# L2 and output norms of the delta-rule heads: four head sums gathered on four partitions, one reciprocal root per group, broadcast back by TensorE

A Trainium2 kernel in raw Bass, reviewed for correctness before it was run.

## The reference

~~~python
import jax, jax.numpy as jnp
from jax import lax
import numpy as np
D_MODEL = 1024
BATCH = 1
SEQ = 1024
DEPTH = 1
DEC_BATCH = 8
DEC_SEQ = 4
PAST_LEN = 8192
PAGE_SIZE = 128
CONV_WIDTH = D_MODEL // 2
CONV_GROUPS = 4
CONV_K = 3
DN_HEADS = 4
DN_HEAD_DIM = D_MODEL // 8
DN_WIDTH = DN_HEADS * DN_HEAD_DIM
DN_CONV_K = 4
DN_CHUNK = 64
PEER_HEADS = 8
PEER_NKEYS = 128
PEER_TOPK = 16
PEER_QDIM = 128
PEER_HALF = PEER_QDIM // 2
PEER_EXPERTS = PEER_NKEYS * PEER_NKEYS
PEER_BLOCK = 256
EPS = 1e-6
SPLIT_SIZES = (CONV_WIDTH, CONV_WIDTH, CONV_WIDTH, 3 * DN_WIDTH, DN_WIDTH, DN_HEADS, DN_HEADS, 2 * D_MODEL)
IN_WIDTH = 3 * CONV_WIDTH + 4 * DN_WIDTH + 2 * DN_HEADS + 2 * D_MODEL
kernel_name = "hybrid_conv_deltanet_peer_step"
def rmsnorm(x, g):
    xf = x.astype(jnp.float32)
    y = xf * lax.rsqrt(jnp.mean(xf * xf, axis=-1, keepdims=True) + EPS) * g.astype(jnp.float32)
    return y.astype(x.dtype)
def l2norm(x):
    return x * lax.rsqrt(jnp.sum(x * x, axis=-1, keepdims=True) + EPS)
def causal_conv(x, buf, w):
    T = x.shape[1]
    K = w.shape[0]
    xp = jnp.concatenate([buf.astype(x.dtype), x], axis=1)
    y = w[0] * xp[:, 0:T]
    for j in range(1, K):
        y = y + w[j] * xp[:, j:j + T]
    return y, xp[:, -(K - 1):]
def gated_delta_chunked(q, k, v, g, beta, s0):
    Bsz, T, H, dk = q.shape
    dv = v.shape[-1]
    C = DN_CHUNK
    n_chunks = -(-T // C)
    pad = n_chunks * C - T
    def prep(a):
        a = jnp.pad(a, [(0, 0), (0, pad)] + [(0, 0)] * (a.ndim - 2))
        a = a.reshape((Bsz, n_chunks, C) + a.shape[2:])
        return jnp.moveaxis(a, 3, 1)
    q, k, v, g, beta = prep(q), prep(k), prep(v), prep(g), prep(beta)
    G = jnp.cumsum(g, axis=-1)
    idx = jnp.arange(C)
    strict = idx[:, None] > idx[None, :]
    causal = idx[:, None] >= idx[None, :]
    diff = G[..., :, None] - G[..., None, :]
    decay = jnp.exp(jnp.where(causal, diff, -jnp.inf))
    kk = jnp.einsum('bhncd,bhnsd->bhncs', k, k)
    m = jnp.where(strict, kk * decay * beta[..., :, None], 0.0)
    a_mat = m + jnp.eye(C, dtype=m.dtype)
    rhs = jnp.concatenate([v * beta[..., None], k * (beta * jnp.exp(G))[..., None]], axis=-1)
    sol = lax.linalg.triangular_solve(a_mat, rhs, left_side=True, lower=True, unit_diagonal=True)
    u, w = sol[..., :dv], sol[..., dv:]
    qk = jnp.einsum('bhncd,bhnsd->bhncs', q, k) * decay
    q_dec = q * jnp.exp(G)[..., None]
    k_dec = k * jnp.exp(G[..., -1:] - G)[..., None]
    g_last = jnp.exp(G[..., -1])
    def step(S, xs):
        u_c, w_c, qk_c, qd_c, kd_c, gl_c = xs
        v_new = u_c - jnp.einsum('bhcd,bhde->bhce', w_c, S)
        o = jnp.einsum('bhcd,bhde->bhce', qd_c, S) + jnp.einsum('bhcs,bhse->bhce', qk_c, v_new)
        S = S * gl_c[..., None, None] + jnp.einsum('bhcd,bhce->bhde', kd_c, v_new)
        return S, o
    xs = tuple(jnp.moveaxis(a, 2, 0) for a in (u, w, qk, q_dec, k_dec, g_last))
    S, o = lax.scan(step, s0, xs)
    o = jnp.transpose(o, (1, 0, 3, 2, 4)).reshape(Bsz, n_chunks * C, H, dv)[:, :T]
    return o, S
def peer(xn, w_query, sub_keys, expert_u, expert_v):
    shape = xn.shape
    xf = xn.reshape(-1, D_MODEL)
    n = xf.shape[0]
    nb = -(-n // PEER_BLOCK)
    xf = jnp.pad(xf, ((0, nb * PEER_BLOCK - n), (0, 0))).reshape(nb, PEER_BLOCK, D_MODEL)
    def block(xb):
        q = (xb @ w_query).reshape(PEER_BLOCK, PEER_HEADS, 2, PEER_HALF)
        s = jnp.einsum('bhpd,phnd->bhpn', q, sub_keys).astype(jnp.float32)
        top_s, top_i = lax.top_k(s, PEER_TOPK)
        cand = top_s[:, :, 0, :, None] + top_s[:, :, 1, None, :]
        best_s, best_j = lax.top_k(cand.reshape(PEER_BLOCK, PEER_HEADS, PEER_TOPK * PEER_TOPK), PEER_TOPK)
        e1 = jnp.take_along_axis(top_i[:, :, 0, :], best_j // PEER_TOPK, axis=-1)
        e2 = jnp.take_along_axis(top_i[:, :, 1, :], best_j % PEER_TOPK, axis=-1)
        eid = e1 * PEER_NKEYS + e2
        gate = jax.nn.softmax(best_s, axis=-1)
        u_sel = expert_u[eid]
        act = jax.nn.gelu(jnp.einsum('bd,bhkd->bhk', xb, u_sel).astype(jnp.float32), approximate=False)
        v_sel = expert_v[eid]
        return jnp.einsum('bhk,bhkd->bd', (gate * act).astype(xb.dtype), v_sel)
    out = lax.map(block, xf)
    return out.reshape(-1, D_MODEL)[:n].reshape(shape)
def decoder_layer(x, buf_a, buf_qkv, s0, g_norm_mix, w_in, w_conv_a, w_conv_qkv, a_log, dt_bias,
                  g_dn_norm, w_out_a, w_out_dn, w_o, g_norm_ffn, w_query, sub_keys, expert_u, expert_v):
    Bsz, T, _ = x.shape
    xn = rmsnorm(x, g_norm_mix)
    proj = xn @ w_in
    offs = [int(o) for o in np.cumsum(SPLIT_SIZES)[:-1]]
    b_c, c_c, h_c, qkv, z, a_raw, b_raw, gates = jnp.split(proj, offs, axis=-1)
    conv_out, new_buf_a = causal_conv(c_c * h_c, buf_a, w_conv_a)
    y_a = (b_c * conv_out) @ w_out_a
    qkv_c, new_buf_qkv = causal_conv(qkv, buf_qkv, w_conv_qkv)
    qkv_c = jax.nn.silu(qkv_c).astype(jnp.float32)
    q, k, v = jnp.split(qkv_c, 3, axis=-1)
    q = l2norm(q.reshape(Bsz, T, DN_HEADS, DN_HEAD_DIM)) * (DN_HEAD_DIM ** -0.5)
    k = l2norm(k.reshape(Bsz, T, DN_HEADS, DN_HEAD_DIM))
    v = v.reshape(Bsz, T, DN_HEADS, DN_HEAD_DIM)
    g = -jnp.exp(a_log.astype(jnp.float32)) * jax.nn.softplus(a_raw.astype(jnp.float32) + dt_bias.astype(jnp.float32))
    beta = jax.nn.sigmoid(b_raw.astype(jnp.float32))
    o, s_new = gated_delta_chunked(q, k, v, g, beta, s0.astype(jnp.float32))
    zf = z.astype(jnp.float32).reshape(Bsz, T, DN_HEADS, DN_HEAD_DIM)
    o = o * lax.rsqrt(jnp.mean(o * o, axis=-1, keepdims=True) + EPS) * g_dn_norm.astype(jnp.float32) * jax.nn.silu(zf)
    y_b = o.reshape(Bsz, T, DN_WIDTH).astype(x.dtype) @ w_out_dn
    gate_a, gate_b = jnp.split(jax.nn.sigmoid(gates), 2, axis=-1)
    h = x + (gate_a * y_a + gate_b * y_b) @ w_o
    h = h + peer(rmsnorm(h, g_norm_ffn), w_query, sub_keys, expert_u, expert_v)
    return h, new_buf_a, new_buf_qkv, s_new.astype(x.dtype)
def trunk(x, bufs_a, bufs_qkv, states, weights, g_norm_final):
    new_a, new_qkv, new_s = [], [], []
    for l in range(DEPTH):
        x, a, c, s = decoder_layer(x, bufs_a[l], bufs_qkv[l], states[l], *[w[l] for w in weights])
        new_a.append(a)
        new_qkv.append(c)
        new_s.append(s)
    return rmsnorm(x, g_norm_final), jnp.stack(new_a), jnp.stack(new_qkv), jnp.stack(new_s)
def setup_inputs(seed: int = 0) -> dict:
    key = jax.random.key(seed)
    ks = jax.random.split(key, 24)
    f32 = jnp.float32
    nrm = lambda k, shp, s: jax.random.normal(k, shp, f32) * s
    return {
        "x_prompt": nrm(ks[0], (BATCH, SEQ, D_MODEL), 1.0),
        "x_sample": nrm(ks[1], (DEC_BATCH, DEC_SEQ, D_MODEL), 1.0),
        "state_conv_a": nrm(ks[2], (DEPTH, DEC_BATCH, CONV_K - 1, CONV_WIDTH), 1.0),
        "state_conv_qkv": nrm(ks[3], (DEPTH, DEC_BATCH, DN_CONV_K - 1, 3 * DN_WIDTH), 1.0),
        "state_delta": nrm(ks[4], (DEPTH, DEC_BATCH, DN_HEADS, DN_HEAD_DIM, DN_HEAD_DIM), 0.3),
        "g_norm_mix": 1.0 + nrm(ks[5], (DEPTH, D_MODEL), 0.02),
        "w_in": nrm(ks[6], (DEPTH, D_MODEL, IN_WIDTH), D_MODEL ** -0.5),
        "w_conv_a": nrm(ks[7], (DEPTH, CONV_K, CONV_WIDTH), CONV_K ** -0.5),
        "w_conv_qkv": nrm(ks[8], (DEPTH, DN_CONV_K, 3 * DN_WIDTH), DN_CONV_K ** -0.5),
        "a_log": jnp.log(jax.random.uniform(ks[9], (DEPTH, DN_HEADS), f32, 1.0, 16.0)),
        "dt_bias": nrm(ks[10], (DEPTH, DN_HEADS), 0.1),
        "g_dn_norm": 1.0 + nrm(ks[11], (DEPTH, DN_HEAD_DIM), 0.02),
        "w_out_a": nrm(ks[12], (DEPTH, CONV_WIDTH, D_MODEL), CONV_WIDTH ** -0.5),
        "w_out_dn": nrm(ks[13], (DEPTH, DN_WIDTH, D_MODEL), DN_WIDTH ** -0.5),
        "w_o": nrm(ks[14], (DEPTH, D_MODEL, D_MODEL), D_MODEL ** -0.5),
        "g_norm_ffn": 1.0 + nrm(ks[15], (DEPTH, D_MODEL), 0.02),
        "w_query": nrm(ks[16], (DEPTH, D_MODEL, PEER_HEADS * PEER_QDIM), D_MODEL ** -0.5),
        "sub_keys": nrm(ks[17], (DEPTH, 2, PEER_HEADS, PEER_NKEYS, PEER_HALF), PEER_HALF ** -0.5),
        "expert_u": nrm(ks[18], (DEPTH, PEER_EXPERTS, D_MODEL), D_MODEL ** -0.5),
        "expert_v": nrm(ks[19], (DEPTH, PEER_EXPERTS, D_MODEL), 0.5),
        "g_norm_final": 1.0 + nrm(ks[20], (D_MODEL,), 0.02),
    }
def reference(x_prompt, x_sample, state_conv_a, state_conv_qkv, state_delta, g_norm_mix, w_in,
              w_conv_a, w_conv_qkv, a_log, dt_bias, g_dn_norm, w_out_a, w_out_dn, w_o, g_norm_ffn,
              w_query, sub_keys, expert_u, expert_v, g_norm_final):
    weights = (g_norm_mix, w_in, w_conv_a, w_conv_qkv, a_log, dt_bias, g_dn_norm, w_out_a, w_out_dn,
               w_o, g_norm_ffn, w_query, sub_keys, expert_u, expert_v)
    bp = x_prompt.shape[0]
    dt = x_prompt.dtype
    zero_a = jnp.zeros((DEPTH, bp, CONV_K - 1, CONV_WIDTH), dt)
    zero_qkv = jnp.zeros((DEPTH, bp, DN_CONV_K - 1, 3 * DN_WIDTH), dt)
    zero_s = jnp.zeros((DEPTH, bp, DN_HEADS, DN_HEAD_DIM, DN_HEAD_DIM), dt)
    y_prompt, conv_a_p, conv_qkv_p, delta_p = trunk(x_prompt, zero_a, zero_qkv, zero_s, weights, g_norm_final)
    y_sample, conv_a_s, conv_qkv_s, delta_s = trunk(x_sample, state_conv_a, state_conv_qkv, state_delta,
                                                    weights, g_norm_final)
    return (y_prompt, y_sample, conv_a_p, conv_qkv_p, delta_p, conv_a_s, conv_qkv_s, delta_s)
_drawn_inputs = setup_inputs
def setup_inputs(seed=0):
    import zlib
    import numpy as np
    out = dict(_drawn_inputs(seed))
    spreads = {}
    factors = {'dt_bias': 2.712, 'g_dn_norm': 3.359, 'g_norm_final': 2.947}
    for name, (base, spread) in spreads.items():
        noise = np.random.default_rng([zlib.crc32(name.encode()), seed]).standard_normal(out[name].shape)
        drawn = base * np.exp(spread * noise) if base else spread * noise
        out[name] = __import__('jax').numpy.asarray(drawn.astype(out[name].dtype))
    for name, factor in factors.items():
        out[name] = (out[name] * factor).astype(out[name].dtype)
    return out
~~~

## The kernel before

This version passed the check below.

Parts that the change does not touch are left out, as marked.

~~~python
from contextlib import ExitStack
import numpy as np
import concourse.bass as bass
from concourse import mybir
F32 = mybir.dt.float32
F32R = mybir.dt.float32r
BF16 = mybir.dt.bfloat16
F16 = mybir.dt.float16
U32 = mybir.dt.uint32
ALU = mybir.AluOpType
ACT = mybir.ActivationFunctionType
AX = mybir.AxisListType
ds = bass.ds
P = 128
D = 1024
KD = D // P
SEQ = 1024
NSEQ, SLEN = 8, 4
TS = NSEQ * SLEN
T = SEQ + TS
TH = T // 3
NT = SEQ // P
H = 4
NQ = 3 * H
EPS = 1e-6
NEG = -1e30
HP = 8
TOPK = 16
NKEYS = 128
PAIRS = HP * TOPK
CAND = [(0, 1, 16), (1, 1, 8), (2, 2, 5), (4, 4, 3), (8, 8, 1)]
ROW_LEN = [cols for _, rows, cols in CAND for _ in range(rows)]
ROW_START = [sum(ROW_LEN[:i]) for i in range(TOPK)]
NCAND = sum(ROW_LEN)
B_QKV, B_AB, B_G, B_Z, B_CONV, B_Y, B_O, B_WQ, NBLK = 0, 12, 13, 29, 33, 45, 53, 61, 69
GE = 4
NG = NKEYS // GE
EARLY = 2
LATE = GE - EARLY
NE = NG * EARLY
SEL_E, WM_E = 4, 2
E0 = SEL_E * (SEQ // P + 1)
GSCALE = 2.0 ** 15
WT = 48
WS = 8
NWB = T // WT
S_MIX, S_FFN, S_FIN, S_CQ, S_CA, S_DN, S_ALOG, S_DT, NSMALL = 0, 8, 16, 24, 72, 84, 85, 86, 88
HQ, HA = 3, 2
PADQ, PADA = HQ + SEQ + NSEQ * (SLEN + HQ), HA + SEQ + NSEQ * (SLEN + HA)
def constants():
# ... lines 51 to 54 left out
    def rows(x):
        return np.concatenate([x, np.zeros((P - TS, x.shape[1]))])
    def level(row, col, l):
        return (row >> (l + 1) == col >> (l + 1)) & (row >> l != col >> l) & (col > row)
    parts = {"ident": lo == hi, "ones": np.ones((P, P)),
             "iota16": np.tile(np.arange(TOPK)[None], (P, 1)),
             "start16": np.tile(np.array(ROW_START)[None], (P, 1)),
# ... lines 62 to 70 left out
    parts["seqcol"] = np.tile(seq.reshape(1, -1), (P, 1))
# ... lines 72 to 78 left out
CONSTANTS, CONST_AT = constants()
NCST = CONSTANTS.shape[1]
# ... lines 81 to 86 left out
def program(nc, xT, wall, small, keys, cst, histq, hista, s_in, u_blk, v_blk,
            yT, convq_out, conva_out, sp_out, ss_out, w_dram, q_dram, act_dram, g_dram):
    with ExitStack() as ctx:
        def sem(name):
            return ctx.enter_context(nc.semaphore(name))
        BASE = -(-nc.sbuf_base // 64) * 64
        arena = ctx.enter_context(nc.sbuf_tensor("arena", [P, (229344 - BASE) // 4 - 8], F32))
# ... lines 94 to 97 left out
        ROW = 4 * T
        XH = at(0, "XH", [P, KD, T], F32R)
        XL = at(8 * ROW, "XL", [P, KD, T], F32R)
        ring = 16 * ROW
        RAW = at(ring, "RAW", [P, 2, D])
        WH = at(ring + 8192, "WH", [P, 2, D], F32R)
        WL = at(ring + 16384, "WL", [P, 2, D], F32R)
        c0 = ring + 24576
        C = at(c0, "C", [P, NCST])
        SW = at(c0 + 4 * NCST, "SW", [P, NSMALL])
# ... lines 108 to 110 left out
        HID = at(r1, "HID", [P, KD, T])
# ... lines 112 to 114 left out
        xt = at(r3 + 3 * ROW, "xt", [P, 2, T])
        QKV = at(r2, "QKV", [P, NQ, T])
        pad = at(r1, "pad", [P, 2, PADQ])
        cy = at(r1 + 8 * PADQ, "cy", [P, 2, PADQ])
        hist = at(r1 + 16 * PADQ, "hist", [P, NQ, NSEQ, HQ])
        new_q = at(r1 + 16 * PADQ + 4 * NQ * 24, "new_q", [P, NQ, NSEQ + 1, HQ])
        ab = at(r3 + 4 * ROW, "ab", [H, 4, T])
        betaT = at(r4, "betaT", [H, T])
        sq2 = at(r1, "sq2", [P, 2, T])
        rn2 = at(r1 + 2 * ROW, "rn2", [P, 2, T])
        DN1 = at(r1, "DN1", [P, 16, 512])
        DN2 = at(r3 + 4 * ROW, "DN2", [P, 8, 512])
        S = at(r4 + ROW, "S", [P, H, P])
        SS = at(r3 + 4 * ROW, "SS", [P, NSEQ, H, P])
        kbgm = at(r1 + 12 * 2048, "kbgm", [P, H, NSEQ, TS])
        qdm = at(r1 + 14 * 2048, "qdm", [P, H, NSEQ, TS])
        gbt = at(r4 + ROW + 2112, "gbt", [P, 2, 8])
        gsc = at(r4 + ROW + 2048, "gsc", [P, 2, 4])
        ekd = at(r4 + ROW + 2080, "ekd", [P, 2, 4])
# ... lines 134 to 136 left out
        OH = at(r3, "OH", [P, H, T], F32R)
        OL = at(r3 + 4 * ROW, "OL", [P, H, T], F32R)
        BH = at(r2, "BH", [P, H, T], F32R)
        BL = at(r2 + 4 * ROW, "BL", [P, H, T], F32R)
# ... lines 141 to 148 left out
        KEYS = at(r2, "KEYS", [P, HP, 2 * NKEYS])
# ... lines 150 to 179 left out
        IOTA = at(oh0, "IOTA", [P, NKEYS, WS], F16)
        HOT1 = at(oh0 + 2048, "HOT1", [P, 2, NKEYS, WS], F16)
        HOT2 = at(oh0 + 6144, "HOT2", [P, 2, NKEYS, WS], F16)
        HOTG = at(oh0 + 10240, "HOTG", [P, 2, 2, NKEYS, WS], F16)
        as0 = oh0 + 10240 + 8192 + 64
        assert o[0] <= as0
        AS = at(as0, "AS", [P, EARLY, T])
# ... lines 187 to 189 left out
        EG = at(c0 + 4 * late, "EG", [P, 4, T], F16)
        AH = at(r2, "AH", [P, GE, T], F32R)
        AL = at(r2 + 4 * ROW, "AL", [P, GE, T], F32R)
        AF = at(r2 + 4 * ROW, "AF", [P, GE, T])
        VRAW = at(r2 + 8 * ROW, "VRAW", [P, 4, GE * P])
        VH = at(r2 + 8 * ROW + 8192, "VH", [P, 2, GE * P], F32R)
        VL = at(r2 + 8 * ROW + 12288, "VL", [P, 2, GE * P], F32R)
        GW = at(r2 + 8 * ROW + 16384, "GW", [P, T, GE])
        assert r2 + 12 * ROW + 16384 <= as0
        PS = ctx.enter_context(nc.psum_tensor("PS", [P, 8, 512], F32))
        def const(name, rows=P):
            a, n = CONST_AT[name]
            return C[0:rows, a:a + n]
        def thirds(ap):
            return ap.rearrange("p (a b) -> p a b", a=3)
        def pset(s, rows=P):
            return PS[0:rows, 3 * s:3 * s + 3, 0:TH]
        in_c, in_w, in_x = sem("in_c"), sem("in_w"), [sem(f"in_x{k}") for k in range(KD // 2)]
# ... lines 208 to 231 left out
        rms_sems = {n: {k: sem(f"{n}_{k}") for k in ("sq", "mm", "rn", "ln")} for n in ("na", "nb", "nc")}
        def rms_act(act, src, r, sq, rows=None, loads=None):
            for k in range(KD):
                if loads is not None and k % 2 == 0:
# ... lines 236 to 238 left out
                if k >= 2:
                    act.wait_ge(r["mm"], k - 1)
                act.activation(sq[:, k % 2, :], src[:, k, :], ACT.Square).then_inc(r["sq"], 1)
            act.wait_ge(r["mm"], KD)
            act.activation(thirds(rn[:, :]), pset(0), ACT.Ln, scale=1.0 / D, bias=EPS).then_inc(r["ln"], 1)
            act.wait_ge(r["ln"], 1)
            act.activation(rn[:, :], rn[:, :], ACT.Exp, scale=-0.5).then_inc(r["rn"], 1)
        def rms_pe(pe, r, sq):
            for k in range(KD):
                pe.wait_ge(r["sq"], k + 1)
                for t in range(3):
                    mm = pe.matmul(PS[:, t, 0:TH], const("ones"), sq[:, k % 2, t * TH:t * TH + TH],
                                   start=k == 0, stop=k == KD - 1)
                mm.then_inc(r["mm"], 1)
        xt_done, xh_done, xl_done = sem("xt_done"), sem("xh_done"), sem("xl_done")
        def norm_act(act, base):
            for k in range(KD):
                act.wait_ge(xt_done, base + k + 1)
                act.activation(XH[:, k, :], xt[:, k % 2, :], ACT.Copy).then_inc(xh_done, 1)
        hist_in, hist_a_in, state_in = sem("hist_in"), sem("hist_a_in"), sem("state_in")
        free_q, evac_q, hist_set, conv_q, silu_q, newq_set = (sem(n) for n in (
            "free_q", "evac_q", "hist_set", "conv_q", "silu_q", "newq_set"))
        out_q, out_a, out_s = sem("out_q"), sem("out_a"), sem("out_s")
        out_y = [sem("out_y0"), sem("out_y1")]
        ab_a, ab_v, ab_p, ab_t = sem("ab_a"), sem("ab_v"), sem("ab_p"), sem("ab_t")
        l2_sq, l2_mm, l2_ln, l2_rn, l2_done = (sem(n) for n in ("l2_sq", "l2_mm", "l2_ln", "l2_rn", "l2_done"))
        zeroed = sem("zeroed")
        g_mm, g_evac, g_out = sem("g_mm"), sem("g_evac"), sem("g_out")
        g_in = [sem("g_in0"), sem("g_in1")]
        dn_in, dn_bc, dn_b, dn_dt, dn_eg, dn_d, dn_e, dn_f, dn_g, dn_bt, dn_x, dn_xs, dn_tt, dn_t = (sem(f"dn_{n}") for n in (
            "in", "bc", "b", "dt", "eg", "d", "e", "f", "g", "bt", "x", "xs", "tt", "t"))
        dn_ks, dn_r, dn_v, dn_vs, dn_o, dn_os, dn_ds, dn_st = (sem(f"dn_{n}") for n in (
            "ks", "r", "v", "vs", "o", "os", "ds", "st"))
        dn_m, dn_vm = sem("dn_m"), sem("dn_vm")
        free_c, silu_z, on_done, oh_h, c_hist, bc_done, bh_done, bl_done = (sem(n) for n in (
# ... lines 274 to 300 left out
        def bank(b, w=P, rows=P):
            return PS[0:rows, b, 0:H * w].rearrange("p (h c) -> p h c", h=H)
        def seqs(buf, base, k, first, n):
            return buf[:, base:base + NSEQ * (SLEN + k)].rearrange(
                "p (s c) -> p s c", s=NSEQ)[:, :, first:first + n]
        def e_bank(slot, t):
            return PS[:, (6 + slot, 4, 5)[t], 0:TH]
        KST, VST, GBC, DIFF, DT, EXPG, KB, KBG, QD, MT, QKT, KDEC = range(12)
        X, VN, TM, BT, RES, TTR, VB = VST, VST, GBC, DIFF, DIFF, DT, KB
        NPAIR = NT // 2
        LEVELS = 7
        LEVELS_S = 2
        @block.sync
        def _(sp):
            for k in range(KD // 2):
                sp.dma_start(HID[:, 2 * k:2 * k + 2, :], xT[:, 2 * k:2 * k + 2, :]).then_inc(in_x[k], 16)
                if k == 0:
                    sp.dma_start(C[:, :], cst).then_inc(in_c, 16)
            sp.dma_start(SW[:, :], small).then_inc(in_w, 16)
            for n in range(2):
                sp.dma_start(RAW[:, n, :], wall[n]).then_inc(raw_in[n], 16)
# ... lines 322 to 371 left out
        def _(pool):
            pool.wait_ge(xl_done, KD)
            pool.dma_start(hist[:, :, :, :], histq).then_inc(hist_in, 16)
            pool.memset(pad[:, :, 0:HQ], 0.0).then_inc(zeroed, 1)
            pool.drain().then_inc(newq_set, 2)
            pool.wait_ge(hist_in, 16)
            with pool.Fori(0, NQ // 2) as i:
                for r in range(2):
# ... lines 380 to 387 left out
                    pool.tensor_copy(new_q[:, ds(2 * i + r, 1), 1:NSEQ + 1, :].rearrange("p n s c -> p (n s) c"),
                                     seqs(pad[:, r, :], HQ + SEQ, HQ, SLEN, HQ)).then_inc(newq_set, 1)
            pool.wait_ge(newq_set, NQ + 2)
            pool.dma_start(convq_out, new_q[:, :, :, :]).then_inc(out_q, 16)
            pool.wait_ge(dn_st, NT + 1)
# ... lines 393 to 398 left out
            pool.dma_start(hist_a[:, :, :, :], hista).then_inc(hist_a_in, 16)
            pool.wait_ge(l2_done, 3 * H)
            pool.memset(pada[:, 0:HA], 0.0)
            pool.wait_ge(hist_a_in, 16)
# ... lines 403 to 432 left out
            pool.iota(iota_b[:, :], pattern=[[1, TOPK]], base=0, channel_multiplier=0,
                      allow_small_or_imprecise_dtypes=True).then_inc(iota_set, 1)
            for j in range(HP):
                pool.wait_ge(free_w, j + 3)
# ... lines 437 to 446 left out
            pool.iota(IOTA[:, :, :], pattern=[[1, NKEYS], [0, WS]], base=0, channel_multiplier=0,
                      allow_small_or_imprecise_dtypes=True).then_inc(iota_set, 1)
            for b in range(2):
                pool.wait_ge(w_out[b], 16 * (NWB // 2 + 1))
# ... lines 451 to 459 left out
        def _(act):
            rms_act(act, HID, rms_sems["na"], sq, loads=in_x)
            split_hi(act, 0, 0, 16, None)
            act.drain().then_inc(free_q, 2)
            norm_act(act, 0)
            act.drain().then_inc(silu_q, 2)
            with act.Fori(0, NQ // 2) as i:
                for r in range(2):
                    split_hi(act, None, 1 - r, 16 * i + (16 + 16 * r), 2 * i + (r + 1))
                    act.wait_ge(newq_set, 2 * i + (r + 1))
                    act.wait_ge(unit_done, 2 * i + (r + 2))
                    act.activation(pad[:, r, HQ:HQ + 2 * TH].rearrange("p (a b) -> p a b", a=2),
# ... lines 472 to 474 left out
                        pad[:, r, HQ + SEQ:PADQ].rearrange("p (s c) -> p s c", s=NSEQ)[:, :, HQ:HQ + SLEN],
                        PS[:, 3 * r + 2, SEQ - 2 * TH:TH].rearrange("p (s c) -> p s c", s=NSEQ), ACT.Copy
                    ).then_inc(evac_q, 1)
                    act.drain().then_inc(free_q, 1)
                    act.wait_ge(conv_q, 2 * i + (r + 3))
                    act.activation(QKV[:, ds(2 * i + r, 1), 0:SEQ].rearrange("p n t -> p (n t)"),
                                   cy[:, r, 0:SEQ], ACT.Silu)
                    act.activation(QKV[:, ds(2 * i + r, 1), SEQ:T].rearrange("p n (s c) -> p (n s) c", s=NSEQ),
                                   seqs(cy[:, r, :], HQ + SEQ, HQ, 0, SLEN), ACT.Silu).then_inc(silu_q, 1)
            split_hi(act, B_AB + 1, 1, 16 * 7, filled(B_AB - 1))
            act.wait_ge(in_w, 16)
            act.wait_ge(unit_done, filled(B_AB))
            act.activation(thirds(ab[:, 0, :]), pset(0, H), ACT.Abs, bias=SW[0:H, S_DT:S_DT + 1])
            act.activation(thirds(ab[:, 1, :]), pset(0, H), ACT.Relu, bias=SW[0:H, S_DT:S_DT + 1])
            act.activation(thirds(betaT[:, :]), PS[32:32 + H, 0:3, 0:TH], ACT.Sigmoid)
            act.drain()
            act.activation(ab[:, 2, :], ab[:, 0, :], ACT.Exp, scale=-1.0)
            act.activation(gsc[0:H, 0, 0:1], SW[0:H, S_ALOG:S_ALOG + 1], ACT.Exp)
            act.drain()
            act.activation(ab[:, 2, :], ab[:, 2, :], ACT.Ln, bias=1.0).then_inc(ab_a, 1)
            act.drain().then_inc(free_q, 1)
            def norms(first, last, src, scale):
                for c in range(first, last):
                    if c >= 2:
                        act.wait_ge(l2_mm, c - 1)
                    act.activation(sq2[:, c % 2, :], QKV[:, src(c), :], ACT.Square).then_inc(l2_sq, 1)
                    if c > first:
                        factors(c - 1, scale)
                factors(last - 1, scale)
            def factors(c, scale):
                act.wait_ge(l2_mm, c + 1)
                if c >= 2:
                    act.wait_ge(l2_done, c - 1)
                act.activation(thirds(rn2[:, c % 2, :]), pset(c % 2), ACT.Ln, scale=scale, bias=EPS).then_inc(l2_ln, 1)
                act.drain()
                act.activation(rn2[:, c % 2, :], rn2[:, c % 2, :], ACT.Exp, scale=-0.5).then_inc(l2_rn, 1)
            act.wait_ge(newq_set, NQ + 2)
            norms(0, 2 * H, lambda c: c, 1.0)
            def dn_exps(u, n, w):
                act.wait_ge(dn_dt, n)
                act.activation(dnh(u, EXPG, w), bank(3 * u, w), ACT.Exp)
                act.activation(ekd[0:w, u, :], PS[0:w, 3 * u + 2, H:2 * H], ACT.Exp)
                act.activation(dnh(u, DT, w, w), dnh(u, DIFF, w, w), ACT.Exp).then_inc(dn_eg, 1)
            def dn_scaled(u, n, w):
                act.wait_ge(dn_e, n)
                for h in range(H):
                    act.activation(dnh(u, VB, P, w)[:, h, :], PS[0:w, 3 * u, h * P:h * P + P], ACT.Copy,
# ... lines 522 to 531 left out
            def dn_evac_o(u, n, w, cols):
                act.wait_ge(dn_o, n)
                act.activation(QKV[:, 0:H, cols], bank(3 * u, w), ACT.Copy).then_inc(dn_os, 1)
            def g_step(i, p):
                if p % 3 != 2:
# ... lines 537 to 566 left out
                    dn_evac_o(u, 2 * i + (u + 1), P, ds(2 * P * i + P * u, P))
            dn_exps(0, NT + 1, TS)
            dn_scaled(0, NT + 1, TS)
            for l in range(LEVELS_S):
                dn_evac_x(0, NT * LEVELS + l + 1, TS)
            dn_evac_v(0, NT + 1, TS)
            dn_evac_o(0, NT + 1, TS, slice(SEQ, T))
            act.drain()
            act.wait_ge(dn_st, NT + 1 + NSEQ)
            norms(2 * H, 3 * H, lambda c: c - 2 * H, 1.0 / P)
            for h in range(H):
                n = B_Z + h
                split_hi(act, n + 1, (n + 1) % 2, 16 * ((n + 1) // 2 + 1), filled(n - 1))
                act.wait_ge(unit_done, filled(n))
                if h >= 2:
                    act.wait_ge(on_done, h - 1)
                if h == 0:
                    act.wait_ge(l2_done, 3 * H)
                act.activation(thirds(zs[:, h % 2, :]), pset(n % 2), ACT.Silu).then_inc(silu_z, 1)
                act.wait_ge(on_done, h + 1)
                act.activation(OH[:, h, :], on[:, h % 2, :], ACT.Copy).then_inc(oh_h, 1)
# ... lines 588 to 593 left out
            with act.Fori(0, KD // 2) as i:
                for q in range(2):
# ... lines 596 to 598 left out
                    row = HID[:, ds(2 * i + q, 1), :].rearrange("p n t -> p (n t)")
                    act.activation(row, row, ACT.Sigmoid).then_inc(sig_done, 1)
                    act.activation(sig[:, q, :], sig[:, q, :], ACT.Sigmoid).then_inc(sig_done, 1)
            act.wait_ge(m_done, KD)
# ... lines 603 to 613 left out
            for j in range(HP):
# ... lines 615 to 619 left out
                act.wait_ge(unit_done, filled(unit_of(n)))
                act.activation(thirds(qrow[:, j % 2, :]), pset(n % 2), ACT.Copy).then_inc(free_w, 1)
            def e_split(slot, used, reads):
                act.wait_ge(e_in[slot], reads)
                act.wait_ge(e_mm, used)
                act.activation(WH[:, slot, :], RAW[:, slot, :], ACT.Copy).then_inc(e_hi, 1)
            def e_block(n, slot, reads, more=True):
                if more:
                    e_split(1 - slot, n + 2, reads + 16 * slot)
# ... lines 629 to 639 left out
            sel_scores()
            def sel_act(i, last):
                for r in range(SEL_E):
                    e_block(SEL_E * i + r, r % 2, 16 * (SEL_E // 2) * i + 16 * (r // 2 + 1))
# ... lines 644 to 647 left out
                    if r == 2:
                        act.wait_ge(sel_b, i + 1)
                        act.activation(gate[:, :], gate[:, :], ACT.Exp).then_inc(sel_e, 1)
            with act.Fori(0, NT) as i:
                sel_act(i, False)
# ... lines 653 to 684 left out
            u_split(1, 16)
            def group_act(g, last):
                act.wait_ge(v_mm, 8 * g + 2)
                for e in range(EARLY):
# ... lines 689 to 692 left out
                for c in range(LATE):
                    act.wait_ge(u_mm, 2 * g + (c + 1))
                    act.activation(thirds(AF[:, EARLY + c, :]), pset(c), ACT.Gelu).then_inc(a_gelu, 1)
                    if c == 0 and not last:
                        u_split(0, 16 * g + 32, 2 * g + 1)
# ... lines 698 to 708 left out
        def _(pe):
# ... lines 710 to 712 left out
            pe.wait_ge(rms_sems["na"]["rn"], 1)
            with pe.Fori(0, NQ // 2) as i:
                for r in range(2):
                    pe.wait_ge(lo_done, 2 * i + (r + 1))
                    pe.wait_ge(free_q, 2 * i + (r + 1))
                    products(pe, r, r, XH, XL, ready=(xl_done, 0) if r == 0 else None).then_inc(unit_done, 1)
            pe.wait_ge(lo_done, B_AB + 1)
            pe.wait_ge(free_q, B_AB + 1)
            products(pe, 0, 0, XH, XL).then_inc(unit_done, 1)
            pe.wait_ge(ab_v, 1)
            for t in range(NT + 1):
                w = P if t < NT else TS
                for k, src in enumerate((ab[:, 3, :], betaT[:, :])):
                    mm = pe.matmul(PS[0:w, 6, 8 * t + H * k:8 * t + H * k + H], src[:, t * P:t * P + w],
                                   C[0:H, 0:H], start=True, stop=True)
            mm.then_inc(ab_p, 1)
            def norms(first, last):
                for c in range(first, last):
                    pe.wait_ge(l2_sq, c + 1)
                    if c >= 2:
                        pe.wait_ge(l2_ln, c - 1)
                    for t in range(3):
                        mm = pe.matmul(PS[:, 3 * (c % 2) + t, 0:TH], const("ones"),
                                       sq2[:, c % 2, t * TH:t * TH + TH], start=True, stop=True)
                    mm.then_inc(l2_mm, 1)
            norms(0, 2 * H)
            def mm4(out, lhs, rhs, start=True, stop=True):
                for h in range(H):
                    ins = pe.matmul(out(h), lhs(h), rhs(h), start=start, stop=stop)
                return ins
            def dn_cum(u, n, w, cols, sfx):
                upto, after = const("upto" + sfx, w)[:, 0:w], const("after" + sfx, w)[:, 0:w]
                pe.wait_ge(dn_in, n)
                pe.wait_ge(dn_os, n)
                mm4(lambda h: bank(3 * u, w)[:, h, :], lambda h: dnh(u, GBC, P, w)[:, h, :], lambda h: upto)
# ... lines 748 to 752 left out
            STEP = 8
            def g_step(i, p):
# ... lines 755 to 766 left out
                if part == 2:
                    mm.then_inc(g_mm, 1)
            def dn_pairs(u, n, w, cols):
                pe.wait_ge(dn_d, n)
# ... lines 771 to 780 left out
            def dn_level_x(u, w, ready, g):
# ... lines 782 to 784 left out
                mm4(lambda h: bank(3 * u, w, w)[:, h, :], lambda h: dnh(u, BT, w, w)[:, h, :],
                    lambda h: dnh(u, TM, w, w)[:, h, :]).then_inc(dn_x, 1)
            def dn_level_t(u, w, n, last):
                pe.wait_ge(dn_xs, n)
                x, tt = dnh(u, X, w, w), dnh(u, TTR, w, w)
# ... lines 790 to 794 left out
            with pe.Fori(0, NPAIR) as i:
# ... lines 796 to 808 left out
                for u in range(2):
                    g_step(i, 32 + 2 * u)
                    pe.wait_ge(dn_st, 2 * i + (u + 1))
                    mm4(lambda h: bank(6)[:, h, :], lambda h: dnh(u, KBG)[:, h, :], lambda h: S[:, h, :]).then_inc(dn_ks, 1)
                    g_step(i, 33 + 2 * u)
                    pe.wait_ge(dn_r, 2 * i + (u + 1))
# ... lines 815 to 817 left out
                    for h in range(H):
                        pe.matmul(bank(3 * u)[:, h, :], S[:, h, :], dnh(u, QD)[:, h, :], start=True, stop=False)
                        mm = pe.matmul(bank(3 * u)[:, h, :], dnh(u, VN)[:, h, :], dnh(u, QKT)[:, h, :], start=False, stop=True)
                    mm.then_inc(dn_o, 1)
                    mm4(lambda h: bank(6)[:, h, :], lambda h: dnh(u, KDEC)[:, h, :], lambda h: dnh(u, VN)[:, h, :]).then_inc(dn_ds, 1)
            pe.wait_ge(g_evac, 6 * KD + 1)
            pe.drain().then_inc(unit_done, 2 * KD)
# ... lines 825 to 831 left out
            for h in range(H):
                for s in range(NSEQ):
                    mm = pe.matmul(PS[0:TS, 6, h * P:h * P + P], kbgm[:, h, s, :], SS[:, s, h, :],
                                   start=s == 0, stop=s == NSEQ - 1)
            mm.then_inc(dn_ks, 1)
            pe.wait_ge(dn_r, NT + 1)
            mm4(lambda h: bank(1, P, TS)[:, h, :], lambda h: dnh(0, TTR, TS, TS)[:, h, :],
                lambda h: dnh(0, RES, P, TS)[:, h, :]).then_inc(dn_v, 1)
            pe.wait_ge(dn_vs, NT + 1)
            for h in range(H):
                for s in range(NSEQ):
                    pe.matmul(bank(0, TS)[:, h, :], SS[:, s, h, :], qdm[:, h, s, :], start=s == 0, stop=False)
                mm = pe.matmul(bank(0, TS)[:, h, :], dnh(0, VN, P, TS)[:, h, :], dnh(0, QKT, TS, TS)[:, h, :],
                               start=False, stop=True)
            mm.then_inc(dn_o, 1)
            for s in range(NSEQ):
                pe.wait_ge(dn_vm, s + 1)
                if s >= 2:
                    pe.wait_ge(dn_st, NT + 1 + s - 1)
                vm = dnh(0, (TM, TTR)[s % 2], P, TS)
                mm4(lambda h: bank(6 + s % 2)[:, h, :], lambda h: dnh(0, KDEC, P, TS)[:, h, :],
                    lambda h: vm[:, h, :]).then_inc(dn_ds, 1)
            pe.wait_ge(dn_st, NT + 1 + NSEQ)
            norms(2 * H, 3 * H)
            pe.wait_ge(l2_rn, 3 * H)
            with pe.Fori(0, (B_Y - B_Z) // 2) as i:
                for r in range(2):
                    pe.wait_ge(lo_done, 2 * i + (B_Z + r + 1))
                    pe.wait_ge(free_c, 2 * i + (r + 1))
                    products(pe, 1 - r, 1 - r, XH, XL).then_inc(unit_done, 1)
            pe.wait_ge(ol_done, H)
            pe.wait_ge(bl_done, H)
            with pe.Fori(0, KD // 2) as i:
                for q in range(2):
# ... lines 866 to 870 left out
            with pe.Fori(0, KD // 2) as i:
                for r in range(2):
                    pe.wait_ge(lo_done, 2 * i + (B_O + r + 1))
                    pe.wait_ge(free_h, 2 * i + (r + 1))
                    products(pe, 1 - r, 1 - r, XH, XL, ready=(ml_done, 0) if r == 0 else None).then_inc(unit_done, 1)
            pe.wait_ge(free_h, KD + 2)
            rms_pe(pe, rms_sems["nb"], sqb)
            pe.wait_ge(rms_sems["nb"]["rn"], 1)
            with pe.Fori(0, HP // 2) as i:
                for r in range(2):
                    pe.wait_ge(lo_done, 2 * i + (B_WQ + r + 1))
                    pe.wait_ge(free_w, 2 * i + (r + 1))
                    products(pe, 1 - r, 1 - r, XH, XL, ready=(xl_done, KD) if r == 0 else None).then_inc(unit_done, 1)
            def sel_scores(n):
                pe.wait_ge(qst_in, 16 * n + 16)
                for h in range(HP):
                    mm = pe.matmul(PS[:, h // 2, (h % 2) * 256:(h % 2) * 256 + 256], qst[:, h, :],
                                   KEYS[:, h, :], start=True, stop=True)
                mm.then_inc(sel_mm, 1)
            STEPS = [(0, p, t) for t in range(3) for p in range(3)] + [
                (k, p, t) for k in range(1, KD) for p in range(3) for t in range(3)]
            def e_block(n, slot, first=0, last=len(STEPS)):
                for at_step in range(first, last):
                    k, p, t = STEPS[at_step]
# ... lines 895 to 901 left out
                if last == len(STEPS):
                    mm.then_inc(e_mm, 1)
            def sel_pe(i, last):
                for r in range(SEL_E):
                    e_block(SEL_E * i + r, r % 2)
# ... lines 907 to 913 left out
                for k, x in enumerate((e1, e2, gate)):
                    mm = pe.matmul(PS[:, 0, k * P:k * P + P], x[:, :], const("ident"), start=True, stop=True)
                mm.then_inc(sel_t, 1)
            pe.wait_ge(keys_in, 16)
            pe.wait_ge(free_w, HP + 2)
# ... lines 919 to 927 left out
            with pe.Fori(0, NWB // 2) as i:
                for s in range(parts):
                    pe.wait_ge(w_hot, 12 * i + (s + 1))
                    pe.wait_ge(w_evac, 12 * i + (s + 1))
                    for t in range(WS):
                        for k in range(2):
                            mm = pe.matmul(PS[:, 2 * (s % 2) + t // 4, (t % 4) * P:(t % 4) * P + P],
                                           HOT1[:, s % 2, :, t], HOTG[:, s % 2, k, :, t], start=k == 0, stop=k == 1)
                    mm.then_inc(w_mm, 1)
                    e, v = divmod(s, parts // WM_E)
                    e_block(WM_E * i + (E0 + e), e, each * v, each * (v + 1))
# ... lines 939 to 942 left out
            def group_pe(g):
# ... lines 944 to 949 left out
                for d, c in order:
# ... lines 951 to 965 left out
                    if c == GE - 1:
                        mm.then_inc(v_mm, 1)
            with pe.Fori(0, NG) as g:
                group_pe(g)
# ... lines 970 to 972 left out
        def _(dve):
            def norm(src, r, col, base):
                dve.wait_ge(r["rn"], 1)
                def low(k):
# ... lines 977 to 993 left out
            LQ = PADQ - HQ
# ... lines 995 to 1001 left out
                        weight = SW[:, ds(8 * i + (S_CQ + 4 * r + t), 1)]
                        if t == 0:
                            dve.tensor_scalar(cy[:, r, 0:LQ], pad[:, r, 0:LQ], weight, None, ALU.mult)
                        else:
                            dve.drain()
                            ins = dve.scalar_tensor_tensor(out=cy[:, r, 0:LQ], in0=pad[:, r, t:t + LQ], scalar=weight,
                                                           in1=cy[:, r, 0:LQ], op0=ALU.mult, op1=ALU.add)
                    ins.then_inc(conv_q, 1)
            split_lo(dve, B_AB + 2, 1)
            dve.wait_ge(ab_a, 1)
            dve.tensor_tensor(ab[:, 3, :], ab[:, 1, :], ab[:, 2, :], ALU.add)
            dve.drain()
            dve.tensor_scalar(ab[:, 3, :], ab[:, 3, :], gsc[0:H, 0, 0:1], -1.0, ALU.mult, ALU.mult).then_inc(ab_v, 1)
            dve.wait_ge(ab_p, 1)
            dve.tensor_copy(gb_tok[:, 0:NT, :].rearrange("p t c -> p (t c)"), PS[:, 6, 0:8 * NT])
            dve.tensor_copy(gb_tok[0:TS, NT, :], PS[0:TS, 6, 8 * NT:8 * NT + 8]).then_inc(ab_t, 1)
            def norms(first, last, row, weight):
                for c in range(first, last):
                    dve.wait_ge(l2_rn, c + 1)
                    dve.scalar_tensor_tensor(out=QKV[:, row(c), :], in0=rn2[:, c % 2, :], scalar=weight(c),
                                             in1=QKV[:, row(c), :], op0=ALU.mult, op1=ALU.mult).then_inc(l2_done, 1)
            norms(0, 2 * H, lambda c: c, lambda c: float(P) ** -0.5 if c < H else 1.0)
            dve.drain()
            def dn_inputs(u, w, cols, tile):
                dve.tensor_copy(dnh(u, KST, w), QKV[:, H:2 * H, cols])
                dve.tensor_copy(dnh(u, VST, w), QKV[:, 2 * H:3 * H, cols])
                dve.tensor_copy(gbt[0:w, u, :], tile)
                dve.tensor_copy(dnh(u, GBC, P, w), tile[:, 0:H].unsqueeze(2).broadcast_to([w, H, P])).then_inc(dn_in, 1)
            def dn_diff(u, n, w, sfx):
                dve.wait_ge(dn_bc, n)
                dve.tensor_copy(gsc[0:w, u, :], PS[0:w, 3 * u + 2, 0:H])
# ... lines 1033 to 1039 left out
            def dn_decay(u, n, w, cols):
                dve.wait_ge(dn_eg, n)
                dve.tensor_tensor(dnh(u, KBG, w), dnh(u, KB, w), dnh(u, EXPG, w), ALU.mult)
                dve.tensor_tensor(dnh(u, QD, w), QKV[:, 0:H, cols], dnh(u, EXPG, w), ALU.mult).then_inc(dn_d, 1)
            def mask(l, w, sfx):
                return const(f"mask{l}{sfx}", w)[:, 0:w].unsqueeze(1).broadcast_to([w, H, w])
            def dn_start(u, n, w, sfx):
# ... lines 1047 to 1053 left out
                dve.tensor_tensor(dnh(u, BT, w, w), dnh(u, MT, w, w), mask(0, w, sfx), ALU.mult).then_inc(dn_t, 1)
            def dn_update(u, n, w, l, last, sfx):
                dve.wait_ge(dn_tt, n)
                if not last:
# ... lines 1058 to 1113 left out
                                      None, ALU.mult).then_inc(dn_vm, 1)
                if s >= 1:
                    dve.wait_ge(dn_ds, NT + s)
                    for h in range(H):
                        last = SLEN * s - 1
                        ins = dve.scalar_tensor_tensor(
                            out=SS[:, s - 1, h, :], in0=SS[:, s - 1, h, :], scalar=dnh(0, EXPG, TS)[:, h, last:last + 1],
                            in1=bank(6 + (s - 1) % 2)[:, h, :], op0=ALU.mult, op1=ALU.add)
                    ins.then_inc(dn_st, 1)
            norms(2 * H, 3 * H, lambda c: c - 2 * H, lambda c: SW[:, S_DN:S_DN + 1])
            dve.wait_ge(out_s, 32)
            dve.drain().then_inc(free_c, 2)
            for h in range(H):
                n = B_Z + h
                split_lo(dve, n + 2, (n + 1) % 2)
                dve.wait_ge(silu_z, h + 1)
                dve.tensor_tensor(on[:, h % 2, :], QKV[:, h, :], zs[:, h % 2, :], ALU.mult).then_inc(on_done, 1)
                dve.drain().then_inc(free_c, 1)
                dve.wait_ge(oh_h, h + 1)
                dve.tensor_tensor(OL[:, h, :], on[:, h % 2, :], OH[:, h, :].bitcast(F32), ALU.subtract).then_inc(ol_done, 1)
            LA = PADA - HA
            for i in range(H):
# ... lines 1136 to 1138 left out
                dve.wait_ge(unit_done, filled(n))
                dve.tensor_copy(thirds(cbuf[:, :]), pset(st)).then_inc(free_c, 1)
                split_lo(dve, n + 3, n % 2)
                dve.wait_ge(unit_done, filled(n + 1))
# ... lines 1143 to 1176 left out
            with dve.Fori(0, KD // 2) as i:
                for q in range(2):
# ... lines 1179 to 1181 left out
                    dve.wait_ge(sig_done, 4 * i + (2 * q + 1))
                    dve.tensor_tensor(row, pset(1), row, ALU.mult).then_inc(y_read, 1)
                    dve.wait_ge(unit_done, 4 * i + filled(B_Y + 2 * q + 1))
                    dve.wait_ge(sig_done, 4 * i + (2 * q + 2))
                    dve.tensor_tensor(thirds(sig[:, q, :]), pset(0), thirds(sig[:, q, :]), ALU.mult).then_inc(y_read, 1)
                    dve.drain()
                    dve.tensor_tensor(row, row, thirds(sig[:, q, :]), ALU.add).then_inc(m_done, 1)
            dve.drain().then_inc(free_h, 2)
            for k in range(KD):
                dve.wait_ge(mh_done, k + 1)
                dve.tensor_tensor(XL[:, k, :], HID[:, k, :], XH[:, k, :].bitcast(F32), ALU.subtract).then_inc(ml_done, 1)
            with dve.Fori(0, KD // 2) as i:
                for r in range(2):
# ... lines 1195 to 1197 left out
                    dve.tensor_tensor(thirds(HID[:, ds(2 * i + r, 1), :].rearrange("p n t -> p (n t)")), pset(1 - r),
                                      thirds(xr[:, r, :]), ALU.add).then_inc(free_h, 1)
            dve.drain()
            norm(HID, rms_sems["nb"], S_FFN, KD)
# ... lines 1202 to 1206 left out
            def sel_dve(i, cols):
# ... lines 1208 to 1258 left out
                def each(x):
                    return x.unsqueeze(3).broadcast_to([w, HP, TOPK, TOPK])
                def row(x):
                    return x.unsqueeze(1).unsqueeze(1).broadcast_to([w, HP, TOPK, TOPK])
                e1v, e2v = (r(x).rearrange("p (h k) -> p h k", h=HP) for x in (e1, e2))
# ... lines 1264 to 1376 left out
def kernel(x_prompt, x_sample, state_conv_a, state_conv_qkv, state_delta, g_norm_mix, w_in, w_conv_a,
# ... lines 1378 to 1438 left out
    ins = [nc.dram_tensor(n, a.shape, F32, kind="ExternalInput").ap() for n, a in arrays.items()]
    got = [nc.dram_tensor(n, s, F32, kind="ExternalOutput").ap() for n, s in outs.items()]
    kept = [nc.dram_tensor(n, s, F32, kind="Internal").ap() for n, s in {
# ... lines 1442 to 1452 left out
~~~

## The change

The q, k and output norms used to spread every head's sum of squares over 128 partitions and run Ln and Exp on a full [128, T] tile per head. The new version accumulates the four heads of a group onto four PSUM rows with one-hot columns taken from `seqcol`. It runs Ln and Exp once per group on `rn4` and broadcasts each row back to 128 partitions with a `sel` matmul, which VectorE multiplies into QKV straight from PSUM. The q and k norms also move ahead of the decay-gate work, so that they start while the a/b projection is still running.

~~~diff
--- before.py
+++ after.py
@@ -120,9 +120,9 @@
         new_q = at(r1 + 16 * PADQ + 4 * NQ * 24, "new_q", [P, NQ, NSEQ + 1, HQ])
         ab = at(r3 + 4 * ROW, "ab", [H, 4, T])
         betaT = at(r4, "betaT", [H, T])
         sq2 = at(r1, "sq2", [P, 2, T])
-        rn2 = at(r1 + 2 * ROW, "rn2", [P, 2, T])
+        rn4 = at(r1 + 2 * ROW, "rn4", [H, 2, T])
         DN1 = at(r1, "DN1", [P, 16, 512])
         DN2 = at(r3 + 4 * ROW, "DN2", [P, 8, 512])
         S = at(r4 + ROW, "S", [P, H, P])
         SS = at(r3 + 4 * ROW, "SS", [P, NSEQ, H, P])
@@ -260,9 +260,9 @@
             "free_q", "evac_q", "hist_set", "conv_q", "silu_q", "newq_set"))
         out_q, out_a, out_s = sem("out_q"), sem("out_a"), sem("out_s")
         out_y = [sem("out_y0"), sem("out_y1")]
         ab_a, ab_v, ab_p, ab_t = sem("ab_a"), sem("ab_v"), sem("ab_p"), sem("ab_t")
-        l2_sq, l2_mm, l2_ln, l2_rn, l2_done = (sem(n) for n in ("l2_sq", "l2_mm", "l2_ln", "l2_rn", "l2_done"))
+        l2_sq, l2_mm, l2_ln, l2_rn, l2_bc, l2_done = (sem(n) for n in ("l2_sq", "l2_mm", "l2_ln", "l2_rn", "l2_bc", "l2_done"))
         zeroed = sem("zeroed")
         g_mm, g_evac, g_out = sem("g_mm"), sem("g_evac"), sem("g_out")
         g_in = [sem("g_in0"), sem("g_in1")]
         dn_in, dn_bc, dn_b, dn_dt, dn_eg, dn_d, dn_e, dn_f, dn_g, dn_bt, dn_x, dn_xs, dn_tt, dn_t = (sem(f"dn_{n}") for n in (
@@ -480,37 +480,39 @@
                     act.activation(QKV[:, ds(2 * i + r, 1), 0:SEQ].rearrange("p n t -> p (n t)"),
                                    cy[:, r, 0:SEQ], ACT.Silu)
                     act.activation(QKV[:, ds(2 * i + r, 1), SEQ:T].rearrange("p n (s c) -> p (n s) c", s=NSEQ),
                                    seqs(cy[:, r, :], HQ + SEQ, HQ, 0, SLEN), ACT.Silu).then_inc(silu_q, 1)
+            def square(c, row):
+                if c >= 2:
+                    act.wait_ge(l2_mm, c - 1)
+                act.activation(sq2[:, c % 2, :], QKV[:, row, :], ACT.Square).then_inc(l2_sq, 1)
+            def factors(g, scale):
+                act.wait_ge(l2_mm, H * g + H)
+                if g == 2:
+                    act.wait_ge(l2_bc, 2 * H)
+                act.activation(thirds(rn4[:, g % 2, :]), pset((g + 1) % 2, H), ACT.Ln, scale=scale, bias=EPS).then_inc(l2_ln, 1)
+                act.drain()
+                act.activation(rn4[:, g % 2, :], rn4[:, g % 2, :], ACT.Exp, scale=-0.5).then_inc(l2_rn, 1)
             split_hi(act, B_AB + 1, 1, 16 * 7, filled(B_AB - 1))
+            act.wait_ge(newq_set, NQ + 2)
+            for c in range(2):
+                square(c, c)
             act.wait_ge(in_w, 16)
             act.wait_ge(unit_done, filled(B_AB))
             act.activation(thirds(ab[:, 0, :]), pset(0, H), ACT.Abs, bias=SW[0:H, S_DT:S_DT + 1])
             act.activation(thirds(ab[:, 1, :]), pset(0, H), ACT.Relu, bias=SW[0:H, S_DT:S_DT + 1])
             act.activation(thirds(betaT[:, :]), PS[32:32 + H, 0:3, 0:TH], ACT.Sigmoid)
-            act.drain()
+            act.drain().then_inc(free_q, 1)
+            for c in range(2, 6):
+                square(c, c)
+            factors(0, 1.0)
+            for c in range(6, 8):
+                square(c, c)
+            factors(1, 1.0)
             act.activation(ab[:, 2, :], ab[:, 0, :], ACT.Exp, scale=-1.0)
             act.activation(gsc[0:H, 0, 0:1], SW[0:H, S_ALOG:S_ALOG + 1], ACT.Exp)
             act.drain()
             act.activation(ab[:, 2, :], ab[:, 2, :], ACT.Ln, bias=1.0).then_inc(ab_a, 1)
-            act.drain().then_inc(free_q, 1)
-            def norms(first, last, src, scale):
-                for c in range(first, last):
-                    if c >= 2:
-                        act.wait_ge(l2_mm, c - 1)
-                    act.activation(sq2[:, c % 2, :], QKV[:, src(c), :], ACT.Square).then_inc(l2_sq, 1)
-                    if c > first:
-                        factors(c - 1, scale)
-                factors(last - 1, scale)
-            def factors(c, scale):
-                act.wait_ge(l2_mm, c + 1)
-                if c >= 2:
-                    act.wait_ge(l2_done, c - 1)
-                act.activation(thirds(rn2[:, c % 2, :]), pset(c % 2), ACT.Ln, scale=scale, bias=EPS).then_inc(l2_ln, 1)
-                act.drain()
-                act.activation(rn2[:, c % 2, :], rn2[:, c % 2, :], ACT.Exp, scale=-0.5).then_inc(l2_rn, 1)
-            act.wait_ge(newq_set, NQ + 2)
-            norms(0, 2 * H, lambda c: c, 1.0)
             def dn_exps(u, n, w):
                 act.wait_ge(dn_dt, n)
                 act.activation(dnh(u, EXPG, w), bank(3 * u, w), ACT.Exp)
                 act.activation(ekd[0:w, u, :], PS[0:w, 3 * u + 2, H:2 * H], ACT.Exp)
@@ -572,9 +574,11 @@
             dn_evac_v(0, NT + 1, TS)
             dn_evac_o(0, NT + 1, TS, slice(SEQ, T))
             act.drain()
             act.wait_ge(dn_st, NT + 1 + NSEQ)
-            norms(2 * H, 3 * H, lambda c: c - 2 * H, 1.0 / P)
+            for c in range(2 * H, 3 * H):
+                square(c, c - 2 * H)
+            factors(2, 1.0 / P)
             for h in range(H):
                 n = B_Z + h
                 split_hi(act, n + 1, (n + 1) % 2, 16 * ((n + 1) // 2 + 1), filled(n - 1))
                 act.wait_ge(unit_done, filled(n))
@@ -718,25 +722,41 @@
                     products(pe, r, r, XH, XL, ready=(xl_done, 0) if r == 0 else None).then_inc(unit_done, 1)
             pe.wait_ge(lo_done, B_AB + 1)
             pe.wait_ge(free_q, B_AB + 1)
             products(pe, 0, 0, XH, XL).then_inc(unit_done, 1)
+            def sums(g):
+                for c in range(H):
+                    pe.wait_ge(l2_sq, H * g + c + 1)
+                    first = CONST_AT["seqcol"][0] + 3 * TS + 4 * (3 - c)
+                    for t in range(3):
+                        mm = pe.matmul(PS[0:H, 3 * ((g + 1) % 2) + t, 0:TH], C[:, first:first + 16:4],
+                                       sq2[:, c % 2, t * TH:t * TH + TH], start=c == 0, stop=c == H - 1)
+                    mm.then_inc(l2_mm, 1)
+            def spread(g):
+                pe.wait_ge(l2_rn, g + 1)
+                for c in range(H * g, H * g + H):
+                    if c == 1:
+                        pe.wait_ge(l2_ln, 2)
+                    if c >= 2:
+                        pe.wait_ge(l2_done, c - 1)
+                    h = c % H
+                    for t in range(3):
+                        mm = pe.matmul(PS[:, 3 * ((c + 1) % 2) + t, 0:TH], const("sel", H)[:, h * P:h * P + P],
+                                       rn4[:, g % 2, t * TH:t * TH + TH], start=True, stop=True)
+                    mm.then_inc(l2_bc, 1)
+            pe.wait_ge(free_q, NQ + 2)
+            sums(0)
+            pe.wait_ge(free_q, NQ + 3)
+            sums(1)
+            spread(0)
+            spread(1)
             pe.wait_ge(ab_v, 1)
             for t in range(NT + 1):
                 w = P if t < NT else TS
                 for k, src in enumerate((ab[:, 3, :], betaT[:, :])):
                     mm = pe.matmul(PS[0:w, 6, 8 * t + H * k:8 * t + H * k + H], src[:, t * P:t * P + w],
                                    C[0:H, 0:H], start=True, stop=True)
             mm.then_inc(ab_p, 1)
-            def norms(first, last):
-                for c in range(first, last):
-                    pe.wait_ge(l2_sq, c + 1)
-                    if c >= 2:
-                        pe.wait_ge(l2_ln, c - 1)
-                    for t in range(3):
-                        mm = pe.matmul(PS[:, 3 * (c % 2) + t, 0:TH], const("ones"),
-                                       sq2[:, c % 2, t * TH:t * TH + TH], start=True, stop=True)
-                    mm.then_inc(l2_mm, 1)
-            norms(0, 2 * H)
             def mm4(out, lhs, rhs, start=True, stop=True):
                 for h in range(H):
                     ins = pe.matmul(out(h), lhs(h), rhs(h), start=start, stop=stop)
                 return ins
@@ -851,10 +871,10 @@
                 vm = dnh(0, (TM, TTR)[s % 2], P, TS)
                 mm4(lambda h: bank(6 + s % 2)[:, h, :], lambda h: dnh(0, KDEC, P, TS)[:, h, :],
                     lambda h: vm[:, h, :]).then_inc(dn_ds, 1)
             pe.wait_ge(dn_st, NT + 1 + NSEQ)
-            norms(2 * H, 3 * H)
-            pe.wait_ge(l2_rn, 3 * H)
+            sums(2)
+            spread(2)
             with pe.Fori(0, (B_Y - B_Z) // 2) as i:
                 for r in range(2):
                     pe.wait_ge(lo_done, 2 * i + (B_Z + r + 1))
                     pe.wait_ge(free_c, 2 * i + (r + 1))
@@ -1007,21 +1027,23 @@
                             ins = dve.scalar_tensor_tensor(out=cy[:, r, 0:LQ], in0=pad[:, r, t:t + LQ], scalar=weight,
                                                            in1=cy[:, r, 0:LQ], op0=ALU.mult, op1=ALU.add)
                     ins.then_inc(conv_q, 1)
             split_lo(dve, B_AB + 2, 1)
+            def norms(g, weight):
+                for c in range(H * g, H * g + H):
+                    row = thirds(QKV[:, c % (2 * H), :])
+                    dve.wait_ge(l2_bc, c + 1)
+                    dve.scalar_tensor_tensor(out=row, in0=pset((c + 1) % 2), scalar=weight, in1=row,
+                                             op0=ALU.mult, op1=ALU.mult).then_inc(l2_done, 1)
+            norms(0, float(P) ** -0.5)
+            norms(1, 1.0)
             dve.wait_ge(ab_a, 1)
             dve.tensor_tensor(ab[:, 3, :], ab[:, 1, :], ab[:, 2, :], ALU.add)
             dve.drain()
             dve.tensor_scalar(ab[:, 3, :], ab[:, 3, :], gsc[0:H, 0, 0:1], -1.0, ALU.mult, ALU.mult).then_inc(ab_v, 1)
             dve.wait_ge(ab_p, 1)
             dve.tensor_copy(gb_tok[:, 0:NT, :].rearrange("p t c -> p (t c)"), PS[:, 6, 0:8 * NT])
             dve.tensor_copy(gb_tok[0:TS, NT, :], PS[0:TS, 6, 8 * NT:8 * NT + 8]).then_inc(ab_t, 1)
-            def norms(first, last, row, weight):
-                for c in range(first, last):
-                    dve.wait_ge(l2_rn, c + 1)
-                    dve.scalar_tensor_tensor(out=QKV[:, row(c), :], in0=rn2[:, c % 2, :], scalar=weight(c),
-                                             in1=QKV[:, row(c), :], op0=ALU.mult, op1=ALU.mult).then_inc(l2_done, 1)
-            norms(0, 2 * H, lambda c: c, lambda c: float(P) ** -0.5 if c < H else 1.0)
             dve.drain()
             def dn_inputs(u, w, cols, tile):
                 dve.tensor_copy(dnh(u, KST, w), QKV[:, H:2 * H, cols])
                 dve.tensor_copy(dnh(u, VST, w), QKV[:, 2 * H:3 * H, cols])
@@ -1119,9 +1141,9 @@
                         ins = dve.scalar_tensor_tensor(
                             out=SS[:, s - 1, h, :], in0=SS[:, s - 1, h, :], scalar=dnh(0, EXPG, TS)[:, h, last:last + 1],
                             in1=bank(6 + (s - 1) % 2)[:, h, :], op0=ALU.mult, op1=ALU.add)
                     ins.then_inc(dn_st, 1)
-            norms(2 * H, 3 * H, lambda c: c - 2 * H, lambda c: SW[:, S_DN:S_DN + 1])
+            norms(2, SW[:, S_DN:S_DN + 1])
             dve.wait_ge(out_s, 32)
             dve.drain().then_inc(free_c, 2)
             for h in range(H):
                 n = B_Z + h
~~~

## The check

The check is the build for the chip, then a run in the instruction-level simulator with its race detector on. The run must end, and the outputs must be finite and agree with the reference within bounds. The ways it can end:

A. it passes
B. a data race: two accesses to the same memory (SBUF, PSUM or DRAM) that nothing orders, a PSUM bank conflict among them
C. a semaphore race: a wait that different increments can meet, or an increment or clear that is not ordered with a wait and can change what the wait sees
D. deadlock or hang: instructions wait on each other for ever, whether the build finds the cycle, the simulator stops, or the run times out
E. NaN or inf turns up in an output or on the way
F. wrong values: finite, but they differ from the reference by more than the check allows
G. a read of memory that was never written or still holds another tile's data, or an access out of bounds
H. the build refuses the kernel: no space, an operand or instruction that the hardware rules do not allow, or a check of the builder such as low-precision accumulation
I. the chip stops the program with an error

## The review, before the run

**One-hot columns.** `first = seqcol + 3*TS + 4*(3-c)` with step 4 reads row s=3 at tokens 4*(3-c+j), j=0..3. If `seqcol` is laid out [NSEQ, TS], as `kbgm`'s shape suggests, the entry is 1 only when 3-c+j = 3, that is j = c. The largest token is 24, below 32, so the slice stays inside the row. The definition of `seq` is not shown, so the layout is an inference. The `sel` layout is inferred too: it must be row h times block h. A strided stationary operand already occurs in `HOT1[:, s % 2, :, t]`.

**PSUM sets.** `sums(0)` writes banks 3-5 after `free_q >= NQ + 2` = 14, which is 2 plus twelve drains, so unit 11 is evacuated. `sums(1)` writes banks 0-2 after 15, the drain that follows the Abs, Relu and Sigmoid reads of the a/b unit.
- `spread` c=0 takes banks 3-5 after `l2_rn >= 1`, when factors(0) has read them.
- c=1 takes banks 0-2 after `l2_ln >= 2`, when factors(1) has read them.
- From c=2 on, `l2_done >= c-1` says VectorE has finished with c-2 in the same set.
- c=8 reuses banks 3-5 after `l2_rn >= 3`. c=9 takes banks 0-2, whose ScalarE readers precede square(8) and whose VectorE readers precede the final `dn_st`.
- The Z products wait for `free_c`, raised after norms(2) and a VectorE drain.

**Accumulation.** Each third has its own bank. `start` is set only at c=0, and no other group enters those banks before the read.

**Counts.** `l2_sq`, `l2_mm`, `l2_bc` and `l2_done` each reach 12; `l2_ln` and `l2_rn` reach 3. The visible waits `l2_done >= 3 * H` still hold, and the old `l2_rn >= 3 * H` is removed. Each of these semaphores has one incrementing engine.

**sq2.** square(c) waits `l2_mm >= c-1`, so sums for c-2 have read that half. Its first writes fall on `pad`. `newq_set >= NQ + 2` covers GpSimd, and `conv_q` = 14 at the last Silu covers VectorE. q and k rows 0-7 precede the loop's last drain, so the squares read settled data.

**rn4.** It lies over `cy` and the tail of `pad`, both finished with. Ln and Exp have a drain between them. Slot 0 is rewritten at g=2 after `l2_bc >= 2 * H`. DN1 overwrites the region only after VectorE saw `l2_bc` = 8, so PE has read it.

**QKV in place.** Row c is rewritten after `l2_bc`, which follows all four squares of its group. The drain before `dn_inputs` remains.

**Moved a/b work.** ScalarE now enters the chunk loop without waiting for VectorE to finish with `ab`. Its visible work there waits on PE or VectorE events. PE reads `ab` before any later step, and PE's read follows `ab_v`, so `ab` reuse stays ordered. Bank 6 is copied to `gb_tok` before `dn_in`; the gate products must not use bank 6 before that. That code is hidden, but bank 6 is also used inside the same loop by `dn_ks`, so bank 7 is the likely choice.

**Deadlock.** ScalarE squares 0 and 1 precede its wait for the a/b unit, and PE posts that unit before `sums(0)`, so `free_q` rises. VectorE's norms need only PE and ScalarE steps that do not depend on `ab_a`. No cycle.

**Shapes and numerics.** K=128, M=4, N=352, then K=4, M=128, N=352: legal, within one bank each. VectorE takes one PSUM tensor and one SBUF tensor. The scales 1, 1, 1/P and weights P^-0.5, 1, `S_DN` match the old ones. Both matmuls stay in F32, so only rounding changes; a flipped expert choice is a remote risk.

Least trusted: the borrowed columns of `seqcol`, then hidden lines that may have relied on the old order of norms and `ab`.

A 0.83, B 0.05, C 0.01, D 0.02, E 0.01, F 0.04, G 0.01, H 0.025, I 0.005

Forecast: A.

## The result

The version passed the check.

## Why

The run ended, the check reported no race, and the values agreed with the reference within its bounds. The lines below show why, as far as the printed code reaches.

**The `free_q` post moved with the reads it covers.** `act.drain().then_inc(free_q, 1)` now stands right after the Abs, Relu and Sigmoid reads of banks 0-2, and raises the count from 14 to 15. PE's `pe.wait_ge(free_q, NQ + 3)` holds `sums(1)` back until then. Had the post stayed in its old place, after the decay-gate Ln, the run would have met a cycle. In ScalarE's order `square(6)` comes before that old place and waits for `l2_mm >= 5`. The fifth count comes from the first head in `sums(1)`, which would be waiting for that post (not run).

**VectorE's norms moved ahead of `ab_p`.** In PE's order `spread(0)` and `spread(1)` come before the a/b matmuls that post `ab_p`, and from c=2 each spread waits for `l2_done >= c - 1`. Left in their old place, the norms would come after `dve.wait_ge(ab_p, 1)`. VectorE would wait for PE's `ab_p`, and PE, at c=2, for VectorE's first `l2_done` (not run).

**PE's order of sums and spreads.** `spread(0)` at c=1 waits for `l2_ln >= 2`, which is `factors(1)`, which needs `l2_mm` = 8. Both `sums` calls come first, so that count arrives without any spread. That wait also keeps c=1 from overwriting the sums of group 1 in banks 0-2. Without it, PE could write while ScalarE's Ln reads the same banks.

**PSUM reuse.** Set numbers alternate by `(g + 1) % 2` for sums and `(c + 1) % 2` for spreads. c=0 and c=8 fall on the set whose sums `l2_rn` has already released. c=1 falls on the set that `l2_ln >= 2` released. The other c, except 9, fall on the set that VectorE released with the increment for c-2. c=9 takes banks 0-2 after the chunk steps have used them; ScalarE's reads there come before `square(8)`, whose post PE has waited for, and VectorE's come before the final `dn_st`.

**`sq2` and `rn4`.** `square(c)` waits for `l2_mm >= c - 1`, which says c-2 has been read. `sq2` takes 8448 of the 8664 bytes of `pad`. `rn4` starts at byte 8448, so on its four partitions it covers the end of `pad` and most of `cy`. The wait `newq_set >= NQ + 2` and the last `conv_q` wait close off the other engines' use. Group 2 rewrites slot 0 only after `act.wait_ge(l2_bc, 2 * H)`.

**QKV in place.** VectorE rewrites row `c % (2 * H)` after `l2_bc >= c + 1`. That implies `l2_rn` for the group, so all four squares have read their rows.

**The one-hot columns.** If `seqcol` holds one row of 32 tokens per sequence, row 3 is one at tokens 12 to 15. Column j reads token 4*(3-c+j), which is 12 only for j = c. An offset one step off would have placed a head's sum on the wrong row and given wrong values (not run).

The evidence leaves some things to inference. The layouts of `seqcol` and `sel`, the PSUM bank of `g_step` and the remaining waits are in omitted lines. The pass supports the readings above but does not display them. No timing is shown, so any gain in speed is open.

## On a chip

A simulator pass on these inputs leaves open whether errors of ScalarE's tabulated Ln and Exp could flip a close expert choice on other inputs; the Trainium skill's "ScalarE: Activation LUTs" reports exp off by up to 165 ULP, measured on inputs in [1,2). It also leaves open whether the reordering saves time: VectorE now reads the factors from PSUM, and no run on a chip is shown.

## The review in hindsight

The forecast was right. The step that decided it was the walk through the PSUM sets: `free_q` at 14 and 15, `l2_rn` for c=0 and c=8, `l2_ln >= 2` for c=1, and `l2_done >= c-1` afterwards, with c=9 argued apart. The one-hot arithmetic, j = c, closed the chief risk of wrong values, with the layout marked as an inference.

One place was thinner than its risk. The deadlock paragraph says that VectorE's norms "need only PE and ScalarE steps that do not depend on `ab_a`" and concludes that there is no cycle. That is true, but the two tight dependencies are not counted out. `square(6)` needs `l2_mm` = 5, which needs `free_q` = 15 to be posted earlier in ScalarE's order. `spread(0)` at c=2 needs `l2_done` = 1, so VectorE's norms must stand before its `ab_p` wait. Both could be read off the diff, and both are places where moving only half of the change would hang.

The guess about the bank used by `g_step` concerned omitted lines and was labelled as a guess.

## What to carry to other kernels

When work moves earlier on one engine, write out the order of waits and posts on each engine again, and check that every post a moved step needs can be issued without that step having run. A post left in its old place can close a cycle even when every count is right. When one PSUM bank holds an accumulated sum and later a broadcast, name the wait that releases each reader before the next writer. The Trainium skill's "PSUM — Partial Sum Buffer" says that two engines on one bank and quadrant at once raise an error rather than stall.
